# A change to a kernel

A Trainium2 kernel in raw Bass. Each change is traced through the code before it is run; then its result is given, and at the end why.

## The inputs

From the reference program:

~~~python
D_MODEL = 2048
BATCH = 1
SEQ = 512
DEPTH = 1
MEM_LEN = 256
HEAD_DIM = 128
N_CONV_GROUPS = 4
CONV_W = N_CONV_GROUPS * HEAD_DIM
CONV_K = 31
N_FOX_HEADS = 8
FOX_W = N_FOX_HEADS * HEAD_DIM
N_MEM_HEADS = 4
MEM_W = N_MEM_HEADS * HEAD_DIM
MIX_W = CONV_W + FOX_W + MEM_W
Q_BLOCK = 128
EPS = 1e-6
FORGET_BIAS_INIT = 2.0
SPLITS = (
    CONV_W,
    2 * CONV_W,
    3 * CONV_W,
    3 * CONV_W + FOX_W,
    3 * CONV_W + 2 * FOX_W,
    3 * CONV_W + 3 * FOX_W,
    3 * CONV_W + 3 * FOX_W + N_FOX_HEADS,
    3 * CONV_W + 4 * FOX_W + N_FOX_HEADS,
    3 * CONV_W + 4 * FOX_W + N_FOX_HEADS + MEM_W,
)
D_IN = 3 * CONV_W + 4 * FOX_W + N_FOX_HEADS + 2 * MEM_W
CHUNK = 64
MIX_WIDTH = D_MODEL
ATT_WIDTH = MIX_WIDTH // 2
HG_WIDTH = MIX_WIDTH - ATT_WIDTH
ATT_HEAD_DIM = 128
ATT_HEADS = ATT_WIDTH // ATT_HEAD_DIM
ATT_LEFT_CHUNKS = 8
ATT_BAND = ATT_LEFT_CHUNKS + 1
MAX_REL = 128
HG_EXPAND = 128
HG_HEADS = HG_WIDTH // HG_EXPAND
HG_KDIM = HG_EXPAND
def setup_inputs(seed=0):
    out = dict(first_inputs(seed))
    for name, value in second_inputs(seed + 1).items():
        if name != "x":
            out[name + "_2"] = value
    return out
def setup_inputs(seed=0):
    import zlib
    import numpy as np
    out = dict(_drawn_inputs(seed))
    spreads = {}
    factors = {'norm_g': 2.717,
     'mem_norm_g': 8.0,
     'b_f': 52.144,
     'conv_b': 7.751,
     'conv_ln_g': 5.496,
     'conv_ln_b': 8.0,
     'b_ada_2': 5.746,
     'q_norm_g_2': 8.0,
     'k_norm_g_2': 8.0,
     'rel_bias_2': 2.972,
     'lower_bounds_2': 2.842}
    for name, (base, spread) in spreads.items():
        noise = np.random.default_rng([zlib.crc32(name.encode()), seed]).standard_normal(out[name].shape)
        drawn = base * np.exp(spread * noise) if base else spread * noise
        out[name] = __import__('jax').numpy.asarray(drawn.astype(out[name].dtype))
    for name, factor in factors.items():
        out[name] = (out[name] * factor).astype(out[name].dtype)
    return out
~~~

## The kernel

This version passes the check below. Parts that the changes do not touch are left out, as marked.

~~~python
from contextlib import ExitStack
import concourse.bass as bass
from concourse import mybir
ALU = mybir.AluOpType
ACT = mybir.ActivationFunctionType
AX_X = mybir.AxisListType.X
F32 = mybir.dt.float32
F32R = mybir.dt.float32r
BF16 = mybir.dt.bfloat16
U16 = mybir.dt.uint16
P = 128
D = 2048
KT = D // P
S = 512
QT = S // P
MEM = 256
MT = MEM // P
# ... lines 18 to 29 left out
ADA_PIECE = D // 2
# ... lines 31 to 39 left out
PHASES = {
    "quad": (1, 4),
    "xnorm": (1, 0),
    "conv": (2, 2),
    "flog": (1, 1),
    "msum": (1, 0),
    "mem": (4, 2),
# ... lines 47 to 75 left out
        self.sem, self.base, self.per = sem, {}, {}
# ... lines 77 to 80 left out
    def at(self, phase, i, k):
        return self.per[phase] * i + (1 + self.base[phase] + k)
class Order:
    def __init__(self, eng, sem):
        self.eng, self.sem, self.n = eng, sem, 0
# ... lines 86 to 97 left out
def build(nc, wt, ada, bias, xT, memT, pw, cols_d, consts_d, starts_d, masks_d, spill, c_row, cum_rows, out):
    ctx = ExitStack()
    with ctx:
        def sb(name, shape, dt=F32, stack=ctx):
            return stack.enter_context(nc.sbuf_tensor(name, shape, dt))
        def sem(name):
            return ctx.enter_context(nc.semaphore(name))
        act_hi = sb("act_hi", [P, KT, S], F32R)
        act_lo = sb("act_lo", [P, KT, S], F32R)
        with ExitStack() as early:
            sb("early_pad", [P, 4, S], F32, early)
            mem_hi = sb("mem_hi", [P, KT, MEM], F32R, early)
        Y = sb("Y", [P, KT, S])
        raw = sb("raw", [P, 2, D])
        w_hi = sb("w_hi", [P, 2, D], F32R)
        w_lo = sb("w_lo", [P, 2, D], F32R)
# ... lines 114 to 129 left out
        wk = sb("wk", [P, 4, S])
# ... lines 131 to 136 left out
        mkv = sb("mkv", [P, 2, NMEMH, MEM])
        ada_ring = mkv[:, :, :, :].rearrange("p a h m -> p a (h m)")
        with ExitStack() as early:
            mem_raw = sb("mem_raw", [P, KT, MEM], F32, early)
        with ExitStack() as early:
            mem_lo = sb("mem_lo", [P, KT, MEM], F32R, early)
        mem_total, mem_norm = ssq_b[:, 0:MEM], ssq_b[:, MEM:2 * MEM]
# ... lines 144 to 148 left out
        c_all = sb("c_all", [P, D], F32, first)
# ... lines 150 to 154 left out
        tp2 = sb("tp2", [P, 2, 1280], F32, second)
        bt = sb("bt", [P, 2 * P + 1], F32, second)
        second.close()
        third = ExitStack()
        hqk = sb("hqk", [P, 2, S], F32, third)
        hq, hk, stage2 = hqk[:, 0, :], hqk[:, 1, :], hqk
        hb = sb("hb", [P, S], F32, third)
        heb = sb("heb", [P, S], F32, third)
        hqd = sb("hqd", [P, S], F32, third)
        hkd = sb("hkd", [P, S], F32, third)
        hz = sb("hz", [P, 2, S], F32, third)
        hd = sb("hd", [P, 2, S], F32, third)
        hvT = sb("hvT", [P, S], F32, third)
        hvn = sb("hvn", [P, QT, P], F32, third)
        hkn = sb("hkn", [P, QT, P], F32, third)
        hA = sb("hA", [P, QT, P], F32, third)
        hS = sb("hS", [P, NCH - 1, P], F32, third)
        starts = sb("starts", [P, S], F32, third)
        third.close()
        ps_p = ctx.enter_context(nc.psum_tensor("ps_p", [P, 2, S], F32))
        ps_s = ctx.enter_context(nc.psum_tensor("ps_s", [P, 2, S], F32))
        ps_t = ctx.enter_context(nc.psum_tensor("ps_t", [P, 2, S], F32))
        ps_o = ctx.enter_context(nc.psum_tensor("ps_o", [P, S], F32))
        ps_x = ctx.enter_context(nc.psum_tensor("ps_x", [P, S], F32))
        s_const = sem("s_const")
        s_cols = sem("s_cols")
        s_mem = [sem(f"s_mem{n}") for n in range(4)]
        s_first = [sem(f"s_first{n}") for n in range(4)]
        s_early = [sem(f"s_early{n}") for n in range(4)]
        first_hi = sem("first_hi")
        first_split = sem("first_split")
        quad_done = sem("quad_done")
        s_x = [sem(f"s_x{n}") for n in range(4)]
        s_raw = [sem("s_raw0"), sem("s_raw1")]
        s_ada = [sem("s_ada0"), sem("s_ada1")]
        s_stage = [sem("s_stage0"), sem("s_stage1")]
        s_bias = sem("s_bias")
        s_pw = sem("s_pw")
        s_store = [sem("s_store0"), sem("s_store1")]
        w_hi_done = sem("w_hi_done")
        w_split = sem("w_split")
        proj_done = sem("proj_done")
        evac = [sem("evac0"), sem("evac1")]
        mem_split = sem("mem_split")
        moving = sem("moving")
        moving_hi = sem("moving_hi")
        conv_in = sem("conv_in")
        conv_out = sem("conv_out")
        ada_used = sem("ada_used")
        sqs = sem("sqs")
        mem_high = sem("mem_high")
        mem_sq = sem("mem_sq")
        mem_added = sem("mem_added")
        sq_x = sem("sq_x")
# ... lines 209 to 218 left out
        value_ready = Count(sem("value_ready"), mem=1, memh=1, fox=1, att=1, hg=1)
        heads_full = Count(sem("heads_full"), memh=1, fox=1, att=1, hg=1)
        heads_done = Count(sem("heads_done"), memh=1, fox=1, att=1, hg=1)
        gates = dict(quad=2, conv=1, flog=2, memh=1, fox=1, gate=4, att=1, hg=3)
        gate_in = Count(sem("gate_in"), quad=2, conv=1, flog=1, memh=1, fox=1, gate=4)
# ... lines 224 to 226 left out
        side_full = Count(sem("side_full"), xnorm=1, msum=1, mem=1, cums=1, fox=1, gate=2,
                     norm2=1, att=3, hg=3)
        side_free = Count(sem("side_free"), xnorm=1, msum=1, mem=1, cums=1, fox=1, gate=2,
# ... lines 230 to 267 left out
        credited = [w_hi_done, w_split, proj_done, *evac, moving, moving_hi] + [
            c.sem for c in (
                qk_ready, scores_full, scores_free, max_ready, exp_done, probs_ready, probsT_full,
                probsT_ready, value_ready, heads_full, heads_done, gate_in, gate_soft, gate_log, gate_sig,
                side_full, side_free, side_in, ln_ready, ln_soft, ln_log, ln_sig, pw_in, pw_full,
# ... lines 273 to 284 left out
        def tile_no(phase, i, j):
            return PHASES[phase][1] * i + (TILE0[phase] + j)
        def half(phase, i, j):
            return PHASES[phase][1] // 2 * i + (TILE0[phase] + j) // 2
        def slot(phase, j):
            return (TILE0[phase] + j) % 2
        def loop(eng, phase, body, peel=0, head=0, order=None):
            n = PHASES[phase][0]
            def once(i):
                if order is not None:
                    order.again()
                body(i)
                if order is not None:
                    order.settle()
            if order is not None:
                order.settle()
            for i in range(head):
                once(i)
            if n - peel - head > 1:
                with eng.Fori(head, n - peel) as i:
                    once(i)
            else:
                peel = n - head
            for i in range(n - peel, n):
                once(i)
# ... lines 310 to 327 stand in the diff
                    return
                sp.wait_ge(w_split, t + ahead)
                s = (TILE0[phase] + j + ahead) % 2
                sp.dma_start(raw[:, s, :], wt[t + ahead]).then_inc(s_raw[s], 16)
            load("quad", 0, 0, 2)
            for g in (2, 3):
                sp.dma_start(Y[:, 4 * g:4 * g + 4, :], xT[:, 4 * g:4 * g + 4, :]).then_inc(s_x[g], 16)
            load("quad", 0, 0)
            sp.dma_start(consts[:, :], consts_d).then_inc(s_const, 16)
            sp.dma_start(masks[:, :, :], masks_d).then_inc(s_const, 16)
            for n in range(4):
                sp.dma_start(mem_raw[:, 4 * n:4 * n + 4, :], memT[:, 4 * n:4 * n + 4, :]).then_inc(s_mem[n], 16)
            for j in range(1, 4):
                load("quad", 0, j)
            loop(sp, "conv", lambda i: [load("conv", i, j) for j in range(2)])
            load("flog", 0, 0)
            loop(sp, "mem", lambda i: [load("mem", i, j) for j in range(2)])
            loop(sp, "memh", lambda i: [load("memh", i, j) for j in range(2)])
            sp.wait_ge(value_ready.sem, value_ready.at("memh", 3, 1))
            sp.wait_ge(scores_full.sem, scores_full.at("memh", 3, 2))
            def ada_piece(g, slot):
                if isinstance(g, int) and g >= ADA_PIECES:
                    return
                if not isinstance(g, int) or g >= 2:
                    sp.wait_ge(ada_used, g - 1)
# ... lines 353 to 370 left out
            def out1(i):
                for j in range(2):
# ... lines 373 to 376 left out
                    if not (isinstance(i, int) and i == 7):
# ... lines 378 to 393 left out
            def out2(i):
                for j in range(2):
# ... lines 396 to 398 left out
                    if not (isinstance(i, int) and i == 7):
# ... lines 400 to 404 left out
        def _(pe):
            mm = pe.matmul
            def project(phase, i, j, hi=act_hi, lo=act_lo, n=S, order=range(KT), hooks=None, use=None):
                s = slot(phase, j)
                pe.wait_ge(w_split, tile_no(phase, i, j) + 2)
                pe.wait_ge(evac[s], half(phase, i, j) + 1)
                for at, k in enumerate(order):
                    if use == "y":
                        pe.wait_ge(moving, 1 + KT + at + 1)
                    elif use == "h":
                        pe.wait_ge(h_odd, at // 2 + 1) if at % 2 else pe.wait_ge(moving, 1 + 2 * KT + at // 2 + 1)
                    elif use == "y2":
                        pe.wait_ge(moving, 1 + 2 * KT + KT // 2 + at + 1)
                    wh, wl = w_hi[:, s, k * P:(k + 1) * P], w_lo[:, s, k * P:(k + 1) * P]
                    o = ps_p[:, s, 0:n]
                    mm(o, wh, hi[:, k, 0:n], start=at == 0, stop=False)
                    mm(o, wh, lo[:, k, 0:n], start=False, stop=False)
                    last = mm(o, wl, hi[:, k, 0:n], start=False, stop=at == KT - 1)
                    if at == KT - 1:
                        last.then_inc(proj_done, 1)
                    if hooks and at in hooks:
                        hooks[at]()
            def side(phase, i, k, body):
                pe.wait_ge(side_free.sem, side_free.at(phase, i, k))
                body().then_inc(side_full.sem, 1)
            def turn_value(phase, i, k, src, n):
                def body():
                    pe.wait_ge(value_ready.sem, value_ready.at(phase, i, 1))
                    for t in range(n):
                        last = pe.transpose(ps_x[:, t * P:(t + 1) * P], src[:, t * P:(t + 1) * P], ident)
                    return last
                side(phase, i, k, body)
            pe.wait_ge(s_cols, 16)
            def mem_sum():
                pe.wait_ge(s_const, 32)
                pe.wait_ge(mem_added, KT)
                pe.wait_ge(mem_split, KT)
                return mm(ps_x[:, 0:MEM], ones, mem_total, start=True, stop=True)
            def x_sum():
                pe.wait_ge(s_const, 32)
                pe.wait_ge(side_in.sem, side_in.at("xnorm", 0, 2))
                mm(ps_x[:, :], ones, ssq_a[:, :], start=True, stop=False)
                return mm(ps_x[:, :], ones, r1[:, :], start=False, stop=True)
            def quad():
                banks = (ps_s[:, 0, :], ps_s[:, 1, :], ps_t[:, 0, :], ps_t[:, 1, :])
                for k in range(KT):
                    g, n = k // 4, k % 4
                    if g == 0:
                        pe.wait_ge(first_split, k + 1)
                    elif n == 0:
                        pe.wait_ge(w_split, TILE0["quad"] + g + 2)
                    pe.wait_ge(moving, 1 + k + 1)
                    if k == KT - 1:
                        side("xnorm", 0, 0, x_sum)
                    for m in range(4):
                        c = slice((n * 4 + m) * P, (n * 4 + m + 1) * P)
                        wh, wl = w_hi[:, g % 2, c], w_lo[:, g % 2, c]
                        mm(banks[m], wh, act_hi[:, k, :], start=k == 0, stop=False)
                        mm(banks[m], wh, act_lo[:, k, :], start=False, stop=False)
# ... lines 464 to 468 left out
            def mem(i):
                project("mem", i, 0, mem_hi, mem_lo, MEM)
                project("mem", i, 1, mem_hi, mem_lo, MEM, hooks={15: lambda: turn_value("mem", i, 0, wk[:, 3, :], MT)})
            def sum_rows(src, phase, i, k):
                def body():
                    pe.wait_ge(side_in.sem, side_in.at(phase, i, k + 1))
                    return mm(ps_x[:, :], ones, src, start=True, stop=True)
                return body
            quad()
            loop(pe, "conv", lambda i: [project("conv", i, j) for j in range(2)])
            project("flog", 0, 0, hooks={8: lambda: side("msum", 0, 0, mem_sum)})
            loop(pe, "mem", mem, head=1)
# ... lines 481 to 495 left out
            def weigh(phase, i, k, v, pt):
                pe.wait_ge(heads_done.sem, heads_done.at(phase, i, 0))
                pe.wait_ge(side_free.sem, side_free.at(phase, i, k))
# ... lines 499 to 503 left out
            def memh(i):
                def s2(b):
                    pe.wait_ge(qk_ready.sem, qk_ready.at("memh", i, 1))
                    pe.wait_ge(scores_free.sem, scores_free.at("memh", i, 0))
                    for t in (2 * b, 2 * b + 1):
                        last = mm(ps_s[:, b, (t % 2) * MEM:(t % 2 + 1) * MEM], qkv[:, 0, t * P:(t + 1) * P],
                                  mkv[:, 0, i, :], start=True, stop=True, skip_group_check=True)
                    last.then_inc(scores_full.sem, 1)
                def t2(j):
                    pe.wait_ge(probs_ready.sem, probs_ready.at("memh", i, 1))
                    pe.wait_ge(probsT_ready.sem, probsT_ready.at("memh", i, 0))
                    for t in range(QT):
                        last = pe.transpose(ps_t[:, j, t * P:(t + 1) * P],
                                            tp[:, 0, t * MEM + j * P:t * MEM + (j + 1) * P], ident)
# ... lines 518 to 529 left out
            def c_columns():
                pe.wait_ge(side_in.sem, side_in.at("cums", 0, 1))
                for t in range(QT):
                    pe.transpose(ps_x[:, t * NFOX:(t + 1) * NFOX], cT[0:NFOX, t * P:(t + 1) * P],
                                 ident[0:NFOX, 0:NFOX])
                for t in range(QT, 2 * QT):
                    last = pe.transpose(ps_x[:, t * NFOX:(t + 1) * NFOX], r1[0:NFOX, (t - QT) * P:(t - QT + 1) * P],
# ... lines 537 to 554 left out
            def channel_sum(k):
                def body():
                    pe.wait_ge(side_in.sem, side_in.at("gate", 0, k + 1))
                    for c in range(NCONV):
                        last = mm(ps_x[:, :], ones, (Y[:, c, :], qkv[:, c, :])[k], start=c == 0, stop=c == NCONV - 1)
# ... lines 560 to 574 left out
            def out1(i):
                first = isinstance(i, int) and i == 0
# ... lines 577 to 579 left out
            def both_sums():
                pe.wait_ge(squares_added.sem, squares_added.at("out1", 7, 1))
                mm(ps_o[:, :], ones, ssq_b[:, :], start=True, stop=False)
                mm(ps_x[:, :], ones, ssq_a[:, :], start=True, stop=False)
                pe.wait_ge(squares_ready.sem, squares_ready.at("out1", 7, 4))
                mm(ps_o[:, :], ones, wk[:, 3, :], start=False, stop=True)
                return mm(ps_x[:, :], ones, wk[:, 1, :], start=False, stop=True)
# ... lines 587 to 603 left out
            def hg(i):
# ... lines 605 to 621 left out
                def turn_keys():
                    pe.wait_ge(level_in.sem, level_in.at("hg", i, 1))
                    for t in range(QT):
                        last = pe.transpose(ps_x[:, t * P:(t + 1) * P], hkd[:, t * P:(t + 1) * P], ident)
                    return last
                def chunk_states():
                    pe.wait_ge(side_free.sem, side_free.at("hg", i, 2))
# ... lines 629 to 658 left out
        def _(act):
# ... lines 660 to 662 left out
            def split(phase, i, j, ahead=1):
                t = tile_no(phase, i, j) + ahead
                if isinstance(t, int) and t >= NTILES:
                    return
                s = (TILE0[phase] + j + ahead) % 2
                act.wait_ge(s_raw[s], 16 * (half(phase, i, j + ahead) + 1))
                act.wait_ge(proj_done, t if not isinstance(t, int) else max(t, 1))
                fn(w_hi[:, s, :], raw[:, s, :], ACT.Copy).then_inc(w_hi_done, 1)
            def rows(dst, src, width, tmp):
                o.step(fn(tmp, src, ACT.Ln, scale=1.0 / width, bias=eps_c))
                o.settle()
                return fn(dst, tmp, ACT.Exp, scale=-0.5)
            def softplus(dst, src, bias=None):
                if bias is None:
                    o.step(fn(dst, src, ACT.Abs))
                else:
                    o.step(fn(dst, src, ACT.Abs, bias=bias))
                o.settle()
                o.step(fn(dst, dst, ACT.Exp, scale=-1.0))
                o.settle()
                return fn(dst, dst, ACT.Ln, bias=one_c[0:dst.shape[0], :])
            def sigmoid(phase, i, j, k, src, dst):
                if src is None:
                    act.wait_ge(proj_done, tile_no(phase, i, j) + 2)
                    src = ps_p[:, slot(phase, j), :]
                else:
                    act.wait_ge(gate_in.sem, gate_in.at(phase, i, k))
                softplus(dst, src).then_inc(gate_soft.sem, 1)
                act.wait_ge(gate_log.sem, gate_log.at(phase, i, k))
                fn(dst, dst, ACT.Exp).then_inc(gate_sig.sem, 1)
            act.wait_ge(s_cols, 16)
            def x_hi(g):
                for k in range(4 * g, 4 * g + 4):
                    if g == 0:
                        act.wait_ge(s_first[k], 16)
                        c = slice(k * S, (k + 1) * S)
                        fn(w_hi[:, 0, c], raw[:, 0, c], ACT.Copy).then_inc(first_hi, 1)
                        act.wait_ge(s_early[k], 16)
                    elif k % 4 == 0:
                        act.wait_ge(s_x[g], 16)
                    fn(act_hi[:, k, :], Y[:, k, :], ACT.Identity, scale=col("norm_g", k)).then_inc(moving_hi, 1)
            def x_squares(g):
                for k in range(4 * g, 4 * g + 4):
                    if k >= 2:
                        act.wait_ge(sq_y if k % 2 else sq_x, k // 2)
                    fn(wk[:, k % 2, :], Y[:, k, :], ACT.Square).then_inc(sqs, 1)
            def mem_highs(g):
                act.wait_ge(s_mem[g], 16)
                for k in range(4 * g, 4 * g + 4):
                    fn(mem_hi[:, k, :], mem_raw[:, k, :], ACT.Identity, scale=col("mem_norm_g", k)).then_inc(mem_high, 1)
            x_hi(0)
            split("quad", 0, 0)
            x_hi(1)
            x_squares(0)
            x_hi(2)
            x_squares(1)
# ... lines 719 to 734 stand in the diff
            loop(act, "conv", conv, head=2, order=o)
# ... lines 736 to 745 stand in the diff
            act.dma_start(cum_rows, cT[0:NFOX, :]).then_inc(s_cum_rows, 16)
            act.wait_ge(c_ready, 1)
# ... lines 748 to 758 stand in the diff
            act.wait_ge(proj_done, tile_no("mem", 3, 1) + 2)
            act.wait_ge(s_cum_rows, 16)
            act.dma_start(Y[:, 4:4 + NFOX, :], cum_rows.unsqueeze(0).broadcast_to([P, NFOX, S])).then_inc(s_cum_all, 16)
            act.wait_ge(s_c_row, 16)
            act.dma_start(c_all[:, :], c_row.rearrange("p k -> (p k)").unsqueeze(0).broadcast_to([P, D])).then_inc(
                s_c_all, 16)
            def gate_exp(phase, i, j, k=1, dst=0, src=None):
                act.wait_ge(heads_done.sem, heads_done.at(phase, i, 0))
                sigmoid(phase, i, j, k, src, wk[:, dst, :])
            def memh(i):
                split("memh", i, 0)
                split("memh", i, 1)
                act.wait_ge(heads_full.sem, heads_full.at("memh", i, 0))
                fn(qkv[:, 3, 0:MEM], mkv[:, 1, i, :], ACT.Copy).then_inc(value_ready.sem, 1)
                act.wait_ge(max_ready.sem, max_ready.at("memh", i, 1))
                for t in range(QT):
                    e = fn(tp[:, 0, t * MEM:(t + 1) * MEM], ps_s[:, t // 2, t % 2 * MEM:(t % 2 + 1) * MEM], ACT.Exp,
                           bias=stat[:, 1, t:t + 1], accum_out=stat[:, 2, t:t + 1])
                    if t % 2:
                        e.then_inc(scores_free.sem, 1)
                    else:
                        o.step(e)
                fn(stat[:, 4, 0:1], one_c, ACT.Copy).then_inc(exp_done.sem, 1)
                for j in range(MT):
# ... lines 783 to 788 left out
            act.wait_ge(side_full.sem, side_full.at("cums", 0, 1))
            o.step(fn(r1c[:, :], ps_x[:, QT * NFOX:2 * QT * NFOX].rearrange("p (t h) -> p t h", h=NFOX)[:, :, 0], ACT.Copy))
            o.settle()
            fn(cn[:, :, :].rearrange("p t h -> p (t h)"), ps_x[:, 0:QT * NFOX], ACT.Copy).then_inc(side_free.sem, 1)
# ... lines 793 to 802 left out
            def value_out(phase, i, j, dst):
# ... lines 804 to 806 left out
                act.sem_inc(evac[slot(phase, j)], 1)
                act.sem_inc(value_ready.sem, 1)
            def value_turned(phase, i, k, dst):
                act.wait_ge(side_full.sem, side_full.at(phase, i, k))
                fn(dst, ps_x[:, :], ACT.Copy).then_inc(side_free.sem, 1)
# ... lines 812 to 826 left out
            def conv_gate(j):
                sigmoid("gate", 0, j, j + 1, wk[:, 1, :], wk[:, 2, :])
# ... lines 829 to 838 left out
            act.wait_ge(side_full.sem, side_full.at("gate", 0, 2))
            rows(wk[:, 0, :], ps_x[:, :], NCONV * P, ssq_b[:, :]).then_inc(side_free.sem, 1)
# ... lines 841 to 873 left out
            def out1(i):
                if not (isinstance(i, int) and i == 0):
# ... lines 876 to 883 left out
            act.wait_ge(side_full.sem, side_full.at("norm2", 0, 1))
            rows(r1[:, :], ps_x[:, :], D, wk[:, 2, :]).then_inc(norm2_rows.sem, 1)
            act.wait_ge(norm2_mean.sem, norm2_mean.at("norm2", 0, 1))
            rows(wk[:, 2, :], wk[:, 3, :], D, wk[:, 2, :]).then_inc(norm2_rows.sem, 1)
# ... lines 888 to 896 left out
            def att(i):
# ... lines 898 to 902 left out
                def norm_rows(j):
                    act.wait_ge(side_full.sem, side_full.at("att", i, j + 1))
                    o.step(fn(wk[:, 1, :], ps_x[:, :], ACT.Ln, scale=1.0 / P, bias=eps_c))
                    o.settle()
                    act.sem_inc(side_free.sem, 1)
# ... lines 908 to 925 left out
            def hg(i):
# ... lines 927 to 949 left out
                sigmoid("hg", i, 1, 2, None, wk[:, 3, :])
                split("hg", i, 2)
                act.wait_ge(side_full.sem, side_full.at("hg", i, 1))
                fn(hkn[:, :, :].rearrange("p t d -> p (t d)"), ps_x[:, :], ACT.Copy).then_inc(side_free.sem, 1)
# ... lines 954 to 960 left out
                sigmoid("hg", i, 3, 3, None, wk[:, 2, :])
                act.wait_ge(side_full.sem, side_full.at("hg", i, 3))
                o.step(fn(ssq_a[:, :], ps_x[:, :], ACT.Ln, scale=1.0 / P, bias=eps_c))
                o.settle()
                act.sem_inc(side_free.sem, 1)
# ... lines 966 to 969 left out
                if k == KT - 1:
                    act.wait_ge(heads_done.sem, heads_done.at("hg", 7, 1))
                elif k == 0:
                    act.wait_ge(heads_done.sem, heads_done.at("hg", 7, 0))
                fn(act_hi[:, k, :], Y[:, k, :], ACT.Copy).then_inc(moving_hi, 1)
            def out2(i):
                split("out2", i, 0)
                split("out2", i, 1)
            loop(act, "out2", out2, peel=1)
        @block.vector
        def _(dve):
            o = Order(dve, own["dve"])
            tt, ts, stt = dve.tensor_tensor, dve.tensor_scalar, dve.scalar_tensor_tensor
            def do(ins):
                o.step(ins)
                o.settle()
            def split(phase, i, j, ahead=1):
                t = tile_no(phase, i, j) + ahead
                if isinstance(t, int) and t >= NTILES:
                    return
                s = (TILE0[phase] + j + ahead) % 2
                dve.wait_ge(w_hi_done, t + 2)
                tt(w_lo[:, s, :], raw[:, s, :], w_hi[:, s, :].bitcast(F32), ALU.subtract).then_inc(w_split, 1)
            def log_sigmoid(phase, i, j, k, dst):
                dve.wait_ge(gate_soft.sem, gate_soft.at(phase, i, k))
                stt(dst, ps_p[:, slot(phase, j), :], 0.0, dst, ALU.min, ALU.subtract).then_inc(gate_log.sem, 1)
                dve.wait_ge(gate_sig.sem, gate_sig.at(phase, i, k))
            dve.wait_ge(s_cols, 16)
            def x_lo(g):
                for k in range(4 * g, 4 * g + 4):
                    if g == 0:
                        dve.wait_ge(first_hi, k + 1)
                        c = slice(k * S, (k + 1) * S)
                        last = tt(w_lo[:, 0, c], raw[:, 0, c], w_hi[:, 0, c].bitcast(F32), ALU.subtract)
                        last.then_inc(first_split, 1)
                    dve.wait_ge(moving_hi, 1 + k + 1)
                    stt(act_lo[:, k, :], Y[:, k, :], col("norm_g", k), act_hi[:, k, :].bitcast(F32), ALU.mult,
                        ALU.subtract).then_inc(moving, 1)
                if g == 0:
                    dve.wait_ge(first_split, 4)
                    dve.sem_inc(w_split, 1)
                    dve.sem_inc(w_hi_done, 1)
            def x_sums(g):
                for k in range(4 * g + 1, 4 * g + 4, 2):
                    dve.wait_ge(sqs, k + 1)
                    if k == 1:
                        ins = dve.tensor_copy(r1[:, :], wk[:, 1, :])
                    else:
                        dve.wait_ge(sq_y, k // 2)
                        ins = tt(r1[:, :], r1[:, :], wk[:, 1, :], ALU.add)
                    ins.then_inc(sq_y if k < KT - 1 else side_in.sem, 1)
            def gate_z(phase, i, k, bank, z):
                o.step(tt(z, bank, r1[:, :], ALU.mult))
                o.settle()
                dve.sem_inc(gate_in.sem, 1)
            def log_sigmoid_z(phase, i, k, z, dst):
                dve.wait_ge(gate_soft.sem, gate_soft.at(phase, i, k))
                stt(dst, z, 0.0, dst, ALU.min, ALU.subtract).then_inc(gate_log.sem, 1)
                dve.wait_ge(gate_sig.sem, gate_sig.at(phase, i, k))
            def mem_lows(g):
                for k in range(4 * g, 4 * g + 4):
                    dve.wait_ge(mem_high, k + 1)
                    dve.wait_ge(mem_sq, k + 1)
                    stt(mem_lo[:, k, :], mem_raw[:, k, :], col("mem_norm_g", k), mem_hi[:, k, :].bitcast(F32), ALU.mult,
                        ALU.subtract).then_inc(mem_split, 1)
            x_lo(0)
            split("quad", 0, 0)
            x_lo(1)
            x_sums(0)
            x_lo(2)
            x_sums(1)
# ... lines 1041 to 1048 stand in the diff
            l0, l1 = col("lower_bounds_2", 0, 8), col("lower_bounds_2", 8, 8)
            do(tt(hcol[:, 0, :], l0, l1, ALU.max))
            do(tt(hcol[:, 3, :], l0, hcol[:, 0, :], ALU.subtract))
            tt(hcol[:, 4, :], l1, hcol[:, 0, :], ALU.subtract).then_inc(conv_in, 1)
            banks = (ps_s[:, 0, :], ps_s[:, 1, :], ps_t[:, 0, :], ps_t[:, 1, :])
            dve.wait_ge(side_free.sem, side_free.at("xnorm", 0, 1))
            for n in range(2):
                dve.wait_ge(quad_done, 2 * n + 1)
                gate_z("quad", 0, n + 1, banks[2 * n], wk[:, 1, :])
                dve.wait_ge(proj_done, 5) if n else dve.wait_ge(quad_done, 2)
                do(tt(upad[:, n, TAPS - 1:TAPS - 1 + S], banks[2 * n + 1], r1[:, :], ALU.mult))
# ... lines 1060 to 1068 stand in the diff
                dve.sem_inc(evac[s0], 1)
                log_sigmoid_z("conv", i, 1, wk[:, 1, :], wk[:, 0, :])
                do(tt(wk[:, 0, :], wk[:, 0, :], r1[:, :], ALU.mult))
                split("conv", i, 1)
                mem_lows(2 * i + 1)
                dve.wait_ge(proj_done, tile_no("conv", i, 1) + 2)
                tt(upad[:, 2 + i, TAPS - 1:TAPS - 1 + S], ps_p[:, s1, :], wk[:, 0, :], ALU.mult).then_inc(evac[s1], 1)
            loop(dve, "conv", conv, head=2, order=o)
            o.settle()
            o.again()
            dve.wait_ge(evac[slot("conv", 1)], half("conv", 1, 1) + 2)
            def conv_tap(tap):
                w0 = COLS["conv_w"][0]
                o.settle()
                for c in range(NCONV):
                    o.step(stt(Y[:, c, :], upad[:, c, bass.ds(tap, S)], cols[:, bass.ds(tap + (w0 + c * TAPS), 1)],
                               Y[:, c, :], ALU.mult, ALU.add))
            split("flog", 0, 0)
            for c in range(NCONV):
                o.step(ts(Y[:, c, :], upad[:, c, 0:S], col("conv_w", c * TAPS), col("conv_b", c), ALU.mult, ALU.add))
            for tap in range(1, TAPS0):
                conv_tap(tap)
            s = slot("flog", 0)
            dve.wait_ge(proj_done, tile_no("flog", 0, 0) + 2)
# ... lines 1093 to 1098 stand in the diff
            dve.wait_ge(gate_soft.sem, gate_soft.at("flog", 0, 1))
            dve.sem_inc(gate_log.sem, 1)
            do(tt(wk[0:NFOX, 2, :], wk[0:NFOX, 2, :], wk[0:NFOX, 1, :], ALU.subtract))
            do(dve.memset(wk[0:NFOX, 3, :], 1.0))
            dve.tensor_tensor_scan(cT[0:NFOX, :], wk[0:NFOX, 3, :], wk[0:NFOX, 2, :], 0.0, ALU.mult,
                                   ALU.add).then_inc(side_in.sem, 1)
            dve.wait_ge(gate_soft.sem, gate_soft.at("flog", 0, 2))
# ... lines 1106 to 1113 stand in the diff
                    dve.wait_ge(side_free.sem, side_free.at("msum", 0, 1))
                dve.wait_ge(side_full.sem, side_full.at("mem", i, 0))
# ... lines 1116 to 1122 stand in the diff
                dve.sem_inc(evac[s1], 1)
            loop(dve, "mem", mem, head=1, order=o)
            o.settle()
            o.again()
            def silu_z(phase, i, j, e, k=1):
                z = wk[:, 1, :]
                dve.wait_ge(proj_done, tile_no(phase, i, j) + 2)
                gate_z(phase, i, k, ps_p[:, slot(phase, j), :], z)
                dve.sem_inc(evac[slot(phase, j)], 1)
                log_sigmoid_z(phase, i, k, z, e)
                do(tt(wk[:, 3, :], z, e, ALU.mult))
            def silu_gate(phase, i, j, e, k=1):
                log_sigmoid(phase, i, j, k, e)
                do(tt(wk[:, 3, :], ps_p[:, slot(phase, j), :], e, ALU.mult))
                dve.sem_inc(evac[slot(phase, j)], 1)
            def memh(i):
                split("memh", i, 0)
                for n in range(TAPS_MEM):
                    conv_tap(TAPS_MEM * i + (TAPS0 + n))
                o.settle()
                dve.wait_ge(proj_done, tile_no("memh", i, 0) + 2)
                dve.wait_ge(heads_full.sem, heads_full.at("memh", i, 0))
                do(stt(qkv[:, 0, :], ps_p[:, slot("memh", 0), :], SCALE, r1[:, :], ALU.mult, ALU.mult))
                dve.sem_inc(evac[slot("memh", 0)], 1)
                dve.sem_inc(qk_ready.sem, 1)
# ... lines 1148 to 1155 left out
                for t in range(QT):
                    e = tp[:, 0, t * MEM:(t + 1) * MEM]
# ... lines 1158 to 1186 left out
            dve.wait_ge(side_free.sem, side_free.at("cums", 0, 1))
# ... lines 1188 to 1207 left out
            def fox(i):
# ... lines 1209 to 1213 left out
                dve.sem_inc(evac[slot("fox", 0)], 1)
# ... lines 1215 to 1220 left out
                dve.sem_inc(evac[slot("fox", 1)], 1)
# ... lines 1222 to 1240 left out
            def conv_gate(j):
                dve.wait_ge(proj_done, tile_no("gate", 0, j) + 2)
                gate_z("gate", 0, j + 1, ps_p[:, slot("gate", j), :], wk[:, 1, :])
                dve.sem_inc(evac[slot("gate", j)], 1)
# ... lines 1245 to 1248 left out
            dve.wait_ge(side_full.sem, side_full.at("gate", 0, 1))
            do(ts(ssq_b[:, :], ps_x[:, :], 1.0 / (NCONV * P), None, ALU.mult))
            dve.sem_inc(side_free.sem, 1)
# ... lines 1252 to 1257 left out
            dve.wait_ge(side_free.sem, side_free.at("gate", 0, 2))
# ... lines 1259 to 1303 left out
            def out1(i):
                for j in range(2):
                    s = slot("out1", j)
                    if not (isinstance(i, int) and i + j == 0):
# ... lines 1308 to 1313 left out
                    dve.sem_inc(evac[s], 1)
# ... lines 1315 to 1321 left out
            dve.sem_inc(side_free.sem, 1)
# ... lines 1323 to 1338 left out
            def att(i):
                def normed(j, gcol):
# ... lines 1341 to 1343 left out
                    dve.sem_inc(evac[s], 1)
# ... lines 1345 to 1376 left out
            def hg(i):
# ... lines 1378 to 1383 left out
                dve.sem_inc(evac[s], 1)
# ... lines 1385 to 1404 left out
                dve.sem_inc(evac[s], 1)
# ... lines 1406 to 1440 left out
                tt(Y[:, 8 + i, :], wk[:, 2, :], wk[:, 3, :], ALU.mult).then_inc(heads_done.sem, 1)
                dve.wait_ge(heads_done.sem, heads_done.at("hg", i, 1))
            loop(dve, "hg", hg, order=o)
            o.settle()
            o.again()
            for k in range(KT):
                dve.wait_ge(moving_hi, 1 + 2 * KT + KT // 2 + k + 1)
                tt(act_lo[:, k, :], Y[:, k, :], act_hi[:, k, :].bitcast(F32), ALU.subtract).then_inc(moving, 1)
            def out2(i):
                for j in range(2):
                    s = slot("out2", j)
                    split("out2", i, j)
                    dve.wait_ge(s_stage[j], 16 * 8 + 16 * i + 16)
                    dve.wait_ge(s_store[j], 16 * 8 + 16 * i)
                    do(stt(wk[:, j, :], stage2[:, j, :], cols[:, bass.ds(2 * i + (COLS["final_g"][0] + j), 1)], r1[:, :],
                           ALU.mult, ALU.mult))
                    dve.wait_ge(proj_done, tile_no("out2", i, j) + 2)
                    o.step(stt(wk[:, j, :], ps_p[:, s, :], mod[:, bass.ds(2 * i + (2 * KT + j), 1)], wk[:, j, :],
                               ALU.mult, ALU.add))
                    o.settle()
                    dve.sem_inc(evac[s], 1)
                    dve.sem_inc(s_out, 1)
            loop(dve, "out2", out2, peel=1, order=o)
        @block.gpsimd
        def _(pool):
            o = Order(pool, own["pool"])
            tt = pool.tensor_tensor
            pool.wait_ge(s_cols, 16)
            for k in range(0, KT, 2):
                pool.wait_ge(sqs, k + 1)
                if k == 0:
                    ins = pool.tensor_copy(ssq_a[:, :], wk[:, 0, :])
                else:
                    pool.wait_ge(sq_x, k // 2)
                    ins = tt(ssq_a[:, :], ssq_a[:, :], wk[:, 0, :], ALU.add)
                ins.then_inc(sq_x if k < KT - 2 else side_in.sem, 1)
            for k in range(KT):
                if k % 4 == 0:
                    pool.wait_ge(s_mem[k // 4], 16)
                m = mem_raw[:, k, :]
                if k == 0:
                    o.step(tt(mem_total, m, m, ALU.mult))
                    o.settle()
                    pool.sem_inc(mem_sq, 1)
                    pool.sem_inc(mem_added, 1)
                else:
                    o.step(tt(mem_norm, m, m, ALU.mult))
                    o.settle()
                    pool.sem_inc(mem_sq, 1)
                    o.step(tt(mem_total, mem_total, mem_norm, ALU.add))
                    o.settle()
                    pool.sem_inc(mem_added, 1)
            def out1(i):
                for j in range(1 if isinstance(i, int) and i == 7 else 2):
# ... lines 1495 to 1504 left out
            def hg(i):
                for n in range(NLEV):
                    pool.wait_ge(level_exps.sem, level_exps.at("hg", i, n + 1))
                    if n == 0:
                        pool.wait_ge(side_full.sem, side_full.at("hg", i, 0))
# ... lines 1510 to 1528 left out
def _tiles(np, w, starts):
    out = np.zeros((len(starts), P, KT, P), np.float32)
    for n, s in enumerate(starts):
        c = w[:, s:min(s + P, w.shape[1])] if not isinstance(s, tuple) else w[:, s[0]:s[1]]
        out[n, :, :, :c.shape[1]] = c.reshape(KT, P, c.shape[1]).transpose(1, 0, 2)
    return out.reshape(len(starts), P, D)
def kernel(**inputs):
# ... lines 1536 to 1542 left out
    CW, FW = NCONV * P, NFOX * P
# ... lines 1544 to 1555 left out
    quad = np.stack([w1[:, c:c + P].reshape(4, 4, P, P).transpose(0, 2, 1, 3) for c in (CW, 0, CW + P, P)], axis=3)
    quad = quad.reshape(4, P, D)
    wt = np.concatenate([
        quad, _tiles(np, w1, first[:5]), _tiles(np, wkv, [t for h in range(NMEMH) for t in (mv + h * P, h * P)]),
# ... lines 1560 to 1604 left out
    arrays = {
# ... lines 1606 to 1609 left out
        "memT": a["mem"][0].T.reshape(KT, P, MEM).transpose(1, 0, 2),
# ... lines 1611 to 1624 left out
    return np.ascontiguousarray(np.asarray(got).reshape(D, S).T)[None]
~~~

## The check

Each version is built for the chip and then run in the instruction-level simulator with its race detector on. The run must end, and the outputs must be finite and agree with the reference within bounds. A version can fail by a data race, a semaphore race, a deadlock, NaN or inf, wrong values, a read of memory that it has not written, or a refusal by the build. The simulator fills memory that was never written with NaN and refuses most reads of bytes that still belong to an earlier tile.

## Change 1, to the kernel above

~~~diff
--- before.py
+++ after.py
@@ -310,18 +310,18 @@
         block = ctx.enter_context(nc.Block())
         @block.sync
         def _(sp):
-            for c in credited:
-                sp.sem_inc(c, 1)
             sp.dma_start(cols[:, :], cols_d).then_inc(s_cols, 16)
-            for n in range(2):
-                sp.sem_inc(evac[n], 2)
-            sp.sem_inc(s_raw[0], 16)
             for k in range(4):
                 c = slice(k * S, (k + 1) * S)
                 sp.dma_start(raw[:, 0, c], wt[0][:, c]).then_inc(s_first[k], 16)
                 sp.dma_start(Y[:, k, :], xT[:, k, :]).then_inc(s_early[k], 16)
             sp.dma_start(raw[:, 1, :], wt[1]).then_inc(s_raw[1], 16)
             sp.dma_start(Y[:, 4:8, :], xT[:, 4:8, :]).then_inc(s_x[1], 16)
+            for c in credited:
+                sp.sem_inc(c, 1)
+            for n in range(2):
+                sp.sem_inc(evac[n], 2)
+            sp.sem_inc(s_raw[0], 16)
             def load(phase, i, j, ahead=3):
                 t = tile_no(phase, i, j)
                 if isinstance(t, int) and t + ahead >= NTILES:
@@ -719,16 +719,19 @@
             split("quad", 0, 1)
             x_hi(3)
             x_squares(2)
+            split("quad", 0, 2)
             x_squares(3)
-            split("quad", 0, 2)
             split("quad", 0, 3)
+            mem_highs(0)
             act.wait_ge(side_full.sem, side_full.at("xnorm", 0, 1))
             rows(r1[:, :], ps_x[:, :], D, wk[:, 3, :]).then_inc(side_free.sem, 1)
-            for n in range(2):
-                sigmoid("quad", 0, n, n + 1, wk[:, 1, :], wk[:, 0, :])
-                mem_highs(n)
+            sigmoid("quad", 0, 0, 1, wk[:, 1, :], wk[:, 0, :])
+            split("conv", 0, 0)
+            sigmoid("quad", 0, 1, 2, wk[:, 1, :], wk[:, 0, :])
+            mem_highs(1)
             def conv(i):
-                split("conv", i, 0)
+                if i:
+                    split("conv", i, 0)
                 sigmoid("conv", i, 0, 1, wk[:, 1, :], wk[:, 0, :])
                 split("conv", i, 1)
                 mem_highs(2 + i)
@@ -736,10 +739,14 @@
             o.settle()
             o.again()
             split("flog", 0, 0)
+            split("mem", 0, 0)
             act.wait_ge(gate_in.sem, gate_in.at("flog", 0, 1))
             softplus(wk[0:NFOX, 1, :], wk[0:NFOX, 0, :]).then_inc(gate_soft.sem, 1)
             act.sem_inc(gate_sig.sem, 1)
             softplus(c_act[:, :], col("c_2", 0, KT)).then_inc(gate_soft.sem, 1)
+            split("mem", 0, 1)
+            act.wait_ge(side_full.sem, side_full.at("msum", 0, 1))
+            rows(mem_norm, ps_x[:, 0:MEM], D, mem_total).then_inc(side_free.sem, 1)
             act.wait_ge(gate_log.sem, gate_log.at("flog", 0, 2))
             fn(c_act[:, :], c_act[:, :], ACT.Exp).then_inc(gate_sig.sem, 1)
             act.wait_ge(side_in.sem, side_in.at("cums", 0, 1))
@@ -748,11 +755,10 @@
             act.dma_start(c_row, c_act[:, :]).then_inc(s_c_row, 16)
             act.wait_ge(conv_in, 1)
             fn(hcol[:, 3:5, :], hcol[:, 3:5, :], ACT.Exp).then_inc(lb_exp, 1)
-            act.wait_ge(side_full.sem, side_full.at("msum", 0, 1))
-            rows(mem_norm, ps_x[:, 0:MEM], D, mem_total).then_inc(side_free.sem, 1)
             def mem(i):
-                split("mem", i, 0)
-                split("mem", i, 1)
+                if not isinstance(i, int):
+                    split("mem", i, 0)
+                    split("mem", i, 1)
                 act.wait_ge(side_full.sem, side_full.at("mem", i, 1))
                 fn(mkv[:, 1, i, :], ps_x[:, 0:MEM], ACT.Copy).then_inc(side_free.sem, 1)
             loop(act, "mem", mem, head=1)
@@ -1041,8 +1047,8 @@
             split("quad", 0, 1)
             x_lo(3)
             x_sums(2)
+            split("quad", 0, 2)
             x_sums(3)
-            split("quad", 0, 2)
             split("quad", 0, 3)
             do(dve.memset(upad[:, :, 0:TAPS - 1], 0.0))
             dve.wait_ge(s_const, 32)
@@ -1060,9 +1066,12 @@
                 log_sigmoid_z("quad", 0, n + 1, wk[:, 1, :], wk[:, 0, :])
                 u = upad[:, n, TAPS - 1:TAPS - 1 + S]
                 do(tt(u, u, wk[:, 0, :], ALU.mult))
+                if n == 0:
+                    split("conv", 0, 0)
             def conv(i):
                 s0, s1 = slot("conv", 0), slot("conv", 1)
-                split("conv", i, 0)
+                if i:
+                    split("conv", i, 0)
                 mem_lows(2 * i)
                 dve.wait_ge(proj_done, tile_no("conv", i, 0) + 2)
                 gate_z("conv", i, 1, ps_p[:, s0, :], wk[:, 1, :])
@@ -1093,6 +1102,7 @@
             z8, b_f = wk[0:NFOX, 0, :], cols[0:NFOX, COLS["b_f"][0]:COLS["b_f"][0] + 1]
             do(tt(z8, ps_p[0:NFOX, s, :], r1[0:NFOX, :], ALU.mult))
             dve.sem_inc(evac[s], 1)
+            split("mem", 0, 0)
             do(ts(z8, z8, b_f, None, ALU.add))
             dve.sem_inc(gate_in.sem, 1)
             do(ts(wk[0:NFOX, 2, :], z8, 0.0, None, ALU.min))
@@ -1106,8 +1116,10 @@
             stt(c_act[:, :], col("c_2", 0, KT), 0.0, c_act[:, :], ALU.min, ALU.subtract).then_inc(gate_log.sem, 1)
             dve.wait_ge(gate_sig.sem, gate_sig.at("flog", 0, 2))
             tt(c_act[:, :], c_act[:, :], col("c_2", 0, KT), ALU.mult).then_inc(c_ready, 1)
+            split("mem", 0, 1)
             def mem(i):
-                split("mem", i, 0)
+                if not isinstance(i, int):
+                    split("mem", i, 0)
                 s0, s1 = slot("mem", 0), slot("mem", 1)
                 dve.wait_ge(proj_done, tile_no("mem", i, 0) + 2)
                 if isinstance(i, int) and i == 0:
@@ -1116,7 +1128,8 @@
                 do(tt(wk[:, 3, 0:MEM], ps_p[:, s0, 0:MEM], mem_norm, ALU.mult))
                 dve.sem_inc(evac[s0], 1)
                 dve.sem_inc(value_ready.sem, 1)
-                split("mem", i, 1)
+                if not isinstance(i, int):
+                    split("mem", i, 1)
                 dve.wait_ge(proj_done, tile_no("mem", i, 1) + 2)
                 o.step(tt(mkv[:, 0, i, :], ps_p[:, s1, 0:MEM], mem_norm, ALU.mult))
                 o.settle()
~~~

### Trace

1. The diff, in order.
 - SP: the `credited` increments move behind eleven DMAs: cols, four pairs of `s_first`/`s_early`, `raw[:, 1, :]`, and `Y[:, 4:8, :]`; the `evac` +2 and the `s_raw[0]` +16, already behind cols, move behind the other ten.
 - ACT: `split("quad", 0, 2)` goes before `x_squares(3)`; `mem_highs(0)` before the xnorm rows; `split("conv", 0, 0)` between the two quad sigmoids.
 - ACT: both splits of mem trip 0 and the msum rows move into the flog part.
 - DVE: the same splits move (quad 2, conv 0, mem 0/0, mem 0/1).
 - Both `mem` bodies skip their splits for an integer trip; `conv` skips its first for i = 0.

2. SP hunk, the facts. Formerly every `sp.sem_inc(c, 1)` ran before the cols DMA. PE, ACT, DVE and pool all begin with `wait_ge(s_cols, 16)`, so each credit preceded any other engine's increment. Now cols is issued first, and `s_cols` can reach 16 with no credit given.

3. Does anything else hold engines back until the credits? `evac`: its first printed DVE increment in conv follows a projection that waited for evac 4//2+1 = 3, which is credit 1 plus 2. It stays ordered. `s_raw[0]`: later loads are issued by SP after the credit, and tile 2 waits for 16*(1+1) = 32. It stays ordered too.

4. `moving_hi` by hand. ACT's `x_hi(0)` at k = 0 waits `s_first[0]` and `s_early[0]`, then increments `moving_hi`; k = 1 waits `s_first[1]` and `s_early[1]`, then increments again. All four DMAs are issued before the credits. Neither trip waits for DVE or for a credited semaphore. DVE at k = 0 does `wait_ge(moving_hi, 1 + k + 1)`, that is 2. The value 2 can be credit + h0, or h0 + h1 with the credit still to come. The same holds for k = 1 at 3: credit + h0 + h1, or h0 + h1 + h2.

5. Could these alternatives be excluded by a chain from SP? The later SP DMAs `raw[:, 1, :]` and `Y[:, 4:8, :]` also precede the credits. Nothing ACT needs for k = 0..3 comes after them. The Trainium skill's big-picture page says the engines run their own streams and meet only through semaphores, so SP's quick issue is not an order. Two different sets of increments can meet the wait.

6. Is the data harmed? Both sets contain h_k, so `act_hi[:, k]` is written in either case. For PE, `moving` >= 2 is met by credit + d0 or by d0 + d1, again both safe. The fault is therefore one of semaphore identity, not of stale bytes. `proj_done` for T = 1 waits for 1, which the credit or PE's first tile could meet.

7. `w_hi_done` for comparison: DVE waits 3 for T = 1, with DVE's own +1, ACT's T = 1 and the credit. Could T = 2 stand in? It needs `s_raw[0]` >= 32, whose tile 2 load SP issues after the credits. That one closes.

8. Quad splits. T = 3 on ACT waits `proj_done` >= 3 (tiles 0 and 1 done). PE's tile 1 needs only k < 8 and T = 1. DVE reaches its T = 3 after `x_sums(2)`, for which `x_squares(2)` came earlier on ACT. `x_squares(3)` at k = 15 needs `sq_y` 7 from DVE's k = 13, after that split. No cycle.

9. `mem_highs(0)` early. `mem_hi` was placed in the region reused by Y: an 8 KiB pad, then 16 KiB, so it covers Y 4..11. The first four slices cover Y 4 and 5. Can DVE still read them in `x_lo(1)`? `split("quad", 0, 3)` ahead of it has T = 4 and waits `proj_done` >= 4, tiles 0..2 done; those matmuls waited `moving` up to k = 11. The quad increment of `proj_done` is in left-out lines; DVE's wait for 5 fits one per tile. Pool reads `mem_raw`, not Y. Closed on that count.

10. Conv T = 5: ACT waits `proj_done` >= 5, all quad tiles. `s_raw[1]` needs 16*(5//2+1) = 48, from tiles 1, 3, 5. DVE's split after gate n = 0 waits `w_hi_done` >= 7, which ACT supplies after sigmoid 0 and before sigmoid 1. With i = 0 skipped in `conv` on both sides, tile 5 is split once.

11. Mem T = 10: ACT waits `proj_done` >= 10, so flog tile 8 is done; `s_raw[0]` needs 96 = 16 + 5*16. DVE gets `w_hi_done` 12 before it gives `gate_in`; ACT's T = 10 copy lies before its `gate_in` wait. T = 11 waits for tile 9, whose `w_split` need of 11 is met by tiles 0..9. Tile 9 needs evac 5 on slot 1: 3 plus tiles 5 and 7. No hook stands in tile 9.

12. The mem loop has head = 1 and then Fori over 1..3: trip 0 is an integer and skips; the others have a register index and split. A middle trip, i = 2, keeps T = 14 and 15. Counts agree.

13. Msum rows earlier: the PE hook waits `mem_added` 16 and `mem_split` 16, the latter from DVE's `mem_lows(3)` in conv 1. ACT's `side_full` wait follows that product, so `mem_total` has been read and pool has finished with `mem_norm`. DVE's `gate_log` 2 waits only for `gate_soft` 2, already given. No cycle and no overwritten reader.

14. Weighing. The moved splits and rows keep counts and lifetimes. The credits do not keep their order: from the first trip, `moving_hi` >= 2 can be met by two different sets, as can `moving` >= 2. The values would probably be right in the run, so the forecast rests on the race detector rejecting that ambiguity. A semaphore race is expected first; some doubt remains because the over-count is harmless.

Verdict before the run: it fails with a semaphore race (chance of passing: 34 in 100).

### Result

The version failed with a semaphore race.

~~~text
SemaphoreRace: Activation (I-3062) increments semaphore 138:moving_hi from 2 to 3 and is not ordered after DVE (I-4038)'s wait for it >= 2, which can be met by SP (I-69) (incremented it to 2) and also by this update: on hardware the wait may pass after either.
~~~

## Trying a fix

Step 4 found this fault. The DVE (I-4038) wait for `moving_hi` >= 2 can be met by the SP (I-69) credit or by the Activation (I-3062) increment. The credits must again precede `s_cols`, which every compute engine awaits; the early tile loads may stay ahead.

~~~diff
--- before.py
+++ after.py
@@ -311,5 +311,4 @@
         @block.sync
         def _(sp):
-            sp.dma_start(cols[:, :], cols_d).then_inc(s_cols, 16)
             for k in range(4):
                 c = slice(k * S, (k + 1) * S)
@@ -323,4 +322,5 @@
                 sp.sem_inc(evac[n], 2)
             sp.sem_inc(s_raw[0], 16)
+            sp.dma_start(cols[:, :], cols_d).then_inc(s_cols, 16)
             def load(phase, i, j, ahead=3):
                 t = tile_no(phase, i, j)
~~~

SP now gives every credit before it issues the cols DMA, so the initial `s_cols` waits order all credits before the other engines' increments. This covers `moving`, `w_hi_done` and `evac` too. The early loads touch no credited semaphore, and all counts stay. The remaining risk is a second fault in the moved splits, the early `mem_highs(0)` over `Y`, or the msum rows; the traced counts for these close, so a pass is likely. Chance of passing: 85 in 100.

The patched version passed the check.

The run confirms that, with the credits again ahead of `s_cols`, the moved splits, `mem_highs(0)` and msum rows pass together; no hunk was tested alone, and the patched version was not run on a chip. The patch cures the fault and keeps ten loads ahead of the credits. It gives up the early issue of cols, which every compute engine awaits. Moving only the `credited` loop back before the cols DMA is another place to mend, not run here.

## Why change 1 failed

The deciding rule, settled from the tools' source: an increment that a wait did not count, and that could take the place of one it counted, is safe only when it is ordered after the wait, or after the increments that the wait counted. ACT's second hi copy follows its first, but neither DVE's wait nor SP's credit. Before the change, the credits preceded the cols DMA, and `act.wait_ge(s_cols, 16)` protected the count.

On a chip (not run) the printed code shows no harm: both sets contain h0, and a late credit only delays a wait. Only the checker objects.

The trace in hindsight. The forecast was right, and by the real cause. Step 4 decided it, with step 2 giving the lost gate and step 5 excluding a chain from SP. Step 6 is false where it says "which the credit or PE's first tile could meet". PE's k = 3 waits `moving` >= 5; `x_lo(0)` gives 4, and k = 4 lies behind DVE's T = 1 split, which needs ACT's T = 1. So tile 0 (likely k = 0 to 3, its increment being left out) needs the `moving` credit, given after the `proj_done` credit: only the credit meets `proj_done` >= 1. The result settles step 14's doubt that a harmless over-count might be accepted. Step 9 rested on left-out lines for quad's `proj_done`. The second ambiguity, `moving` >= 2, is absent from the patched version, where PE and DVE wait for `s_cols`, whose DMA is issued after the credits.

To carry over. When initial semaphore credits move behind a DMA whose semaphore opens the other engines, recount the first waits with the credit still missing and see whether a later increment can take its place.
